# A change to a kernel

A Trainium2 kernel in Tile for eight cores. Each change is traced through the code before it is run; then its result is given, and at the end why.

## The inputs

From the reference program:

~~~python
D_MODEL = 2048
BATCH = 1
SEQ = 512
DEPTH = 1
D_MIX = D_MODEL
D_CONV = D_MIX // 2
CONV_WIDTH = 3
N_HEADS = 8
HEAD_DIM = 128
D_ATTN = N_HEADS * HEAD_DIM
N_KV_HEADS = 2
GQA_GROUP = N_HEADS // N_KV_HEADS
D_KV = N_KV_HEADS * HEAD_DIM
N_BRANCH = 3
CMP_LEN = 32
CMP_STRIDE = 16
CMP_HIDDEN = 256
SLC_LEN = 64
N_SLC = 16
WINDOW = 512
Q_BLOCK = 128
ROPE_THETA = 10000.0
D_FF = 4 * D_MODEL
EPS = 1e-6
FORCE_BONUS = 1e4
D_IN = 3 * D_CONV + D_ATTN + 2 * N_BRANCH * D_KV + N_BRANCH * N_HEADS
kernel_name = "hybrid_shortconv_nsa_adaln_block"
_drawn_inputs = setup_float32
def setup_float32(seed: int = 0) -> dict:
    key = jax.random.key(0)
    ks = jax.random.split(key, 24)
    f32 = jnp.float32
    def nrm(k, shape, s):
        return jax.random.normal(k, shape, f32) * s
    L = DEPTH
    return {
        "x": nrm(ks[0], (BATCH, SEQ, D_MODEL), 1.0),
        "c": nrm(ks[1], (BATCH, D_MODEL), 1.0),
        "w_ada": nrm(ks[2], (L, D_MODEL, 6 * D_MODEL), 0.5 * D_MODEL ** -0.5),
        "b_ada": nrm(ks[3], (L, 6 * D_MODEL), 0.02),
        "norm1_g": 1.0 + nrm(ks[4], (L, D_MODEL), 0.02),
        "w_in": nrm(ks[5], (L, D_MODEL, D_IN), D_MODEL ** -0.5),
        "conv_w": nrm(ks[6], (L, CONV_WIDTH, D_CONV), CONV_WIDTH ** -0.5),
        "conv_b": nrm(ks[7], (L, D_CONV), 0.02),
        "cmp_pe_k": nrm(ks[8], (L, CMP_LEN, HEAD_DIM), 0.1),
        "cmp_pe_v": nrm(ks[9], (L, CMP_LEN, HEAD_DIM), 0.1),
        "cmp_w1_k": nrm(ks[10], (L, CMP_LEN * HEAD_DIM, CMP_HIDDEN), (CMP_LEN * HEAD_DIM) ** -0.5),
        "cmp_w2_k": nrm(ks[11], (L, CMP_HIDDEN, HEAD_DIM), CMP_HIDDEN ** -0.5),
        "cmp_w1_v": nrm(ks[12], (L, CMP_LEN * HEAD_DIM, CMP_HIDDEN), (CMP_LEN * HEAD_DIM) ** -0.5),
        "cmp_w2_v": nrm(ks[13], (L, CMP_HIDDEN, HEAD_DIM), CMP_HIDDEN ** -0.5),
        "gnorm_conv_g": 1.0 + nrm(ks[14], (L, D_CONV), 0.02),
        "gnorm_attn_g": 1.0 + nrm(ks[15], (L, D_ATTN), 0.02),
        "w_out": nrm(ks[16], (L, D_MIX, D_MODEL), D_MIX ** -0.5),
        "norm2_g": 1.0 + nrm(ks[17], (L, D_MODEL), 0.02),
        "w_ff1": nrm(ks[18], (L, D_MODEL, D_FF), D_MODEL ** -0.5),
        "w_ff2": nrm(ks[19], (L, D_FF, D_MODEL), D_FF ** -0.5),
        "normf_g": 1.0 + nrm(ks[20], (D_MODEL,), 0.02),
    }
def setup_float32(seed=0):
    import zlib
    import numpy as np
    out = dict(_drawn_inputs(seed))
    spreads = {}
    factors = {'norm1_g': 7.133,
     'conv_b': 191.53,
     'cmp_pe_k': 8.0,
     'cmp_pe_v': 13.234,
     'gnorm_conv_g': 112.316,
     'gnorm_attn_g': 109.901,
     'norm2_g': 18.091,
     'normf_g': 24.011}
    for name, (base, spread) in spreads.items():
        noise = np.random.default_rng([zlib.crc32(name.encode()), seed]).standard_normal(out[name].shape)
        drawn = base * np.exp(spread * noise) if base else spread * noise
        out[name] = __import__('jax').numpy.asarray(drawn.astype(out[name].dtype))
    for name, factor in factors.items():
        out[name] = (out[name] * factor).astype(out[name].dtype)
    return out
def setup_inputs():
    return {k: jnp.asarray(v).astype(jnp.bfloat16) for k, v in setup_float32(0).items()}
~~~

## The kernel

This version passes the check below. Parts that the changes do not touch are left out, as marked.

~~~python
import numpy as np
import ml_dtypes
import concourse.bass as bass
from concourse import mybir
BF = mybir.dt.bfloat16
F32 = mybir.dt.float32
FP = mybir.dt.float16
ALU = mybir.AluOpType
ACT = mybir.ActivationFunctionType
AX = mybir.AxisListType
EPS = 1e-6
ALL = [list(range(8))]
EIGHT = ("core_a", "core_b", "hbm")
def input_shard_spec():
    return {
        "norm1_g": (None, EIGHT),
        "norm2_g": (None, EIGHT),
        "conv_w": (None, None, EIGHT),
        "conv_b": (None, EIGHT),
        "gnorm_conv_g": (None, EIGHT),
        "gnorm_attn_g": (None, EIGHT),
        "normf_g": (EIGHT,),
# ... lines 23 to 47 left out
def kernel(tc, ins, outs):
    nc = tc.nc
    V, S, G, P, SP = nc.vector, nc.scalar, nc.gpsimd, nc.tensor, nc.sync
    out = outs[0]
    ET = mybir.EngineType
# ... lines 53 to 66 left out
    def spd(after=None, **kw):
        d = SP.dma_start(**kw)
        prev = after or (last[-1] if last else None)
        if prev is not None:
            tc.add_manual_dep(
                d.ins, prev.ins.name,
                mybir.DependencyInfo(mybir.DependencyClass.NoSync, mybir.DependencyReason.SCHED_ONLY),
                reason="issue order",
            )
        last.append(d)
        return d
    def wload(o, i, depth=3):
        ins_ = spd(out=o, in_=i)
        if len(chain) >= depth:
            tc.add_manual_dep(
                ins_.ins,
                chain[-depth].ins.name,
                mybir.DependencyInfo(mybir.DependencyClass.Sync, mybir.DependencyReason.DATA),
                reason="dma depth",
            )
        chain.append(ins_)
        return ins_
    def hold(load, until):
        tc.add_manual_dep(
            load.ins, until.ins.name,
            mybir.DependencyInfo(mybir.DependencyClass.Sync, mybir.DependencyReason.DATA),
            reason="exchange first",
        )
    pending = []
    def fill(ns):
        t = 0
        while pending and t < ns:
            try:
                t += next(pending[0])
            except StopIteration:
                pending.pop(0)
    def drain(gen):
        if gen in pending:
            while pending[0] is not gen:
                fill(1)
            while pending and pending[0] is gen:
                fill(1)
    with (
# ... lines 110 to 112 left out
    ):
        def ps(tag, shape, dt=F32):
            n = {"mm": 2, "s": 3, "t": 2, "o": 1}[tag]
            return PS.tile(shape, dt, tag=tag, bufs=n, name="ps_" + tag)
        ident = K.tile([128, 128], BF, name="ident")
        idf = K.tile([128, 128], F32, name="idf")
        cc = K.tile([128, 2], F32, name="cc")
        mhalf = K.tile([128, 4], F32, name="mhalf")
        ones = K.tile([128, 1], BF, name="ones")
        epsb = K.tile([128, 1], F32, name="epsb")
        wff1 = K.tile([128, 16, 1024], BF, name="wff1")
        vec = K.tile([128, 40], F32, name="vec")
        xo = K.tile([128, 4, 256], BF, name="xo")
        g12 = K.tile([128, 2, 256], BF, name="g12")
        nfB = K.tile([128, 256], F32, name="nfB")
        m2 = K.tile([128, 4], F32, name="m2")
        e1 = K.tile([128, 8, 4], F32, name="e1")
        hb = K.tile([128, 4 * 8 * 259], BF, name="hb")
        hT = hb[:, 0:8192].bitcast(FP).rearrange("p (k t) -> p k t", k=16)
        h2T = hb[:].rearrange("p (c r f) -> p c r f", c=4, r=8)
        h2p = [K.tile([128, 259], BF, name=f"h2p{c}") for c in range(4)]
        x1b = [K.tile([128, 256], BF, name=f"x1b{c}") for c in range(4)]
        g2c = K.tile([128, 2], FP, name="g2c")
        sc = K.tile([128, 16], FP, name="sc")
        jk2 = K.tile([128, 256], BF, name="jk2")
        r2B = K.tile([128, 4, 128], F32, name="r2B")
        r2s = K.tile([128, 2, 2, 2], BF, name="r2s")
# ... lines 140 to 144 left out
        def rsq(o, ss, scale, tmp, eng=V):
            eng.tensor_scalar(out=tmp, in0=ss, scalar1=scale, scalar2=EPS, op0=ALU.mult, op1=ALU.add)
            G.tensor_tensor(out=o, in0=tmp, in1=mhalf[:, 0 : o.shape[-1]], op=ALU.pow)
        with tc.sbuf_pool(name="early", bufs=1) as E, tc.sbuf_pool(name="wk", bufs=2) as W:
            tab = E.tile([128, 1280], FP, name="tab")
            msk = E.tile([128, 256], BF, name="msk")
# ... lines 151 to 154 left out
            ycA = [E.tile([128, 8, 258], BF, name=f"ycA{h}") for h in range(2)]
            yaA = [E.tile([128, 8, 129], BF, name=f"yaA{c}") for c in range(4)]
            wgA = E.tile([128, 8, 48], BF, name="wgA")
            kvA = E.tile([128, 8, 512], FP, name="kvA")
            hidA = E.tile([128, 8, 62], BF, name="hidA")
            gA = E.tile([128, 8, 3], F32, name="gA")
            xnA = E.tile([128, 4, 8, 256], FP, tag="b16", bufs=2, name="xnA")
# ... lines 162 to 169 left out
            def ag(o, i, pat="R p f -> S p R f", a2a=False):
                s = sem.pop(0)
                kw = dict(rearrange=pat) if a2a else dict(repeat=pat)
                inc = cc1.remote_dma_broadcast_einops(o, i, remote_sem=s, **kw)
                cc1.wait_inc(s, inc, acquire=[o])
            crow = E.tile([16, 128], BF, name="crow")
            rows1 = E.tile([15, 128], BF, name="rows1")
            V.memset(rows1[:], 1.0)
            sel = E.tile([15, 4], BF, name="sel")
            rowsP = E.tile([16, 128], BF, name="rowsP")
            rows3 = E.tile([10, 128], BF, name="rows3")
            ada1 = E.tile([128, 16, 2, 256], BF, tag="b16", bufs=2, name="ada")
            xs = E.tile([128, 2, 512], BF, name="xs")
            xnS = E.tile([128, 2, 512], FP, name="xnS")
            pairF = E.tile([128, 128], F32, name="pairF")
# ... lines 185 to 188 left out
            warm = E.tile([128, 4], F32, name="warm")
# ... lines 190 to 196 left out
            def f1load(mp, depth, khs=(0, 1)):
                for kh in khs:
                    wff1_.append(wload(
                        wff1[:, 8 * kh : 8 * kh + 8, 256 * mp : 256 * mp + 256],
                        f1src[:, 8 * kh : 8 * kh + 8, 256 * mp : 256 * mp + 256],
                        depth=depth,
                    ))
# ... lines 204 to 208 left out
            def ada_load(t, js):
                ls_ = []
                for kh in range(2):
                    for n, j in js:
                        w_ = wload(
                            t[:, 8 * kh : 8 * kh + 8, n, :],
                            asrc[:, 8 * kh : 8 * kh + 8, j, bass.ds(pidS * 256, 256)],
                        )
                        ls_.append(w_)
                return ls_
            ada_load(ada1, [(0, 0), (1, 1)])
            wgp = E.tile([128, 2, 24], BF, name="wgp")
# ... lines 221 to 225 left out
            wkv = E.tile([128, 16, 256], BF, tag="w8", bufs=2, name="wkv")
# ... lines 227 to 231 left out
            wqc = [E.tile([128, 16, 128], BF, tag="wqc", bufs=4, name=f"wqc{n}") for n in range(4)]
# ... lines 233 to 237 left out
            def needs(inst, key):
                for d in cond_a[key]:
                    tc.add_manual_dep(
                        inst.ins, d.ins.name,
                        mybir.DependencyInfo(mybir.DependencyClass.Sync, mybir.DependencyReason.DATA),
                        reason="loaded under a condition",
                    )
            def either(key, out_, k_, v_):
                a_ = spd(out=out_, in_=k_, cond=isk)
                b_ = spd(after=last[-2], out=out_, in_=v_, cond=isv)
                cond_a.setdefault(key, []).append(a_)
                tc.declare_no_dep(b_.ins, a_.ins, reason="only one of the two runs")
            spd(out=msk[:], in_=d_msk[:, 0:256])
            either("pe", rowsP[:], ins["cmp_pe_k"][0, :, :], ins["cmp_pe_v"][0, :, :])
            cw1 = E.tile([128, 16, 256], BF, tag="w8", bufs=2, name="cw1")
# ... lines 253 to 276 left out
            cw2 = E.tile([128, 2, 2, 128], BF, name="cw2")
            for n, nm in enumerate(("cmp_w2_k", "cmp_w2_v")):
                spd(out=cw2[:, n, :, :], in_=ins[nm][0, :, :].rearrange("(p t) n -> p t n", p=128))
            ada2 = E.tile([128, 16, 1, 256], BF, tag="b16", bufs=2, name="ada2")
            ada_load(ada2, [(0, 2)])
            wout = E.tile([128, 16, 256], BF, tag="w8", bufs=2, name="wout")
# ... lines 283 to 285 left out
            ada3 = E.tile([128, 16, 2, 256], BF, tag="b16", bufs=2, name="ada3")
# ... lines 287 to 294 left out
            def b_of(j):
                return vec[:, j : j + 7 : 6]
            def gemv(t, pg, ns=(0, 1), lhs=None, start=True):
                lhs = lhs or (lambda kt, n, h: t[:, kt, n, h * 128 : (h + 1) * 128])
                w = pg.shape[-1]
                for kh in range(2):
                    for n in ns:
                        for kt in range(8 * kh, 8 * kh + 8):
                            for h in range(2):
                                P.matmul(
                                    pg[:, 2 * (n - ns[0]) + h, :],
                                    lhsT=lhs(kt, n, h),
                                    rhs=sc[:, kt : kt + 1].to_broadcast([128, w]),
                                    start=(start and kt == 0 and n == ns[0] and h == 0),
                                    stop=(kt == 15 and n == ns[-1] and h == 1),
                                )
                                yield 33
            def steps(g, n=1000):
                for _ in range(n):
                    if next(g, None) is None:
                        return
            jk = E.tile([128, 2, 512], BF, tag="jkz", name="jk")
            sab = E.tile([128, 2], F32, name="sab")
            rr = E.tile([128, 1], F32, name="rr")
            tmp1 = E.tile([128, 1], F32, name="tmp1")
# ... lines 320 to 341 left out
            cT = E.tile([128, 16], F32, name="cT")
            V.tensor_copy(cT[:], pc[:])
            th = E.tile([128, 16], F32, name="th")
# ... lines 345 to 356 left out
            dg = E.tile([128, 128], FP, name="dg")
            V.tensor_scalar(out=dg[:], in0=ident[:], scalar1=rr[:], scalar2=None, op0=ALU.mult)
            for q in range(2):
                pt = ps("mm", [128, 4, 128])
                for k in range(4):
                    P.matmul(
# ... lines 363 to 370 left out
            def xpiece(g):
                ag(xnA[:, g, :, :], xnS[:, g % 2, 256 * (g // 2) : 256 * (g // 2) + 256])
            xpiece(0)
            pv = ps("t", [128, 15], BF)
            P.transpose(pv[:], rows1[:], ident[0:15, 0:15])
            V.tensor_copy(vec[:, 0:14], pv[:, 0:14])
            pg = ps("t", [128, 4, 1])
            e1p = E.tile([128, 4], F32, name="e1p")
            P.matmul(pg[:, :, 0], lhsT=rows1[:], rhs=sel[:], start=True, stop=False)
            steps(gemv(ada1, pg, start=False))
            e1done = V.tensor_tensor(out=e1p[:, 0:2], in0=pg[:, 2:4, 0], in1=vec[:, 12:14], op=ALU.mult)
            V.tensor_copy(e1p[:, 2:4], pg[:, 0:2, 0])
            hold(wkv_[1], e1done)
# ... lines 384 to 400 left out
            ckv = E.tile([128, 512], FP, tag="c1", name="ckv")
            skv = E.tile([128, 512], FP, tag="c2", name="skv")
            V.tensor_scalar(out=ckv[:], in0=cosT, scalar1=cc[:, 0:1], scalar2=cc[:, 1:2], op0=ALU.mult, op1=ALU.add)
            V.tensor_scalar(out=skv[:], in0=sinT, scalar1=cc[:, 0:1], scalar2=None, op0=ALU.mult)
            def projg(w, pm, k0=0, k1=16):
                for kt in range(k0, k1):
                    P.matmul(pm[:], lhsT=w(kt), rhs=hT[:, kt, :], start=(kt == 0), stop=(kt == 15))
                    yield 263
            def rope1(pm, scale):
                u = W.tile([128, 512], FP, name="u")
                S.activation(u[:], pm[:], ACT.Copy, scale=scale)
                return u
            def rope2(u, co, si, dst):
                pr = ps("t", [128, 512])
                P.matmul(pr[:], lhsT=rotM, rhs=u[:], start=True, stop=True)
                a = W.tile([128, 512], FP, bufs=1, name="ra")
                b = W.tile([128, 512], FP, bufs=1, name="rb")
                V.tensor_tensor(out=a[:], in0=u[:], in1=co, op=ALU.mult)
                V.tensor_tensor(out=b[:], in0=pr[:], in1=si, op=ALU.mult)
                return V.tensor_tensor(out=dst, in0=a[:], in1=b[:], op=ALU.add)
            kvS = E.tile([128, 8, 512], FP, name="kvS")
            pm0 = ps("mm", [128, 512])
            pm1 = ps("mm", [128, 512])
            for k in range(4):
                steps(projg(lambda kt: wkv[:, kt, 0:128], pm0, 4 * k, 4 * k + 4))
# ... lines 426 to 432 left out
            u1_ = rope1(pm1, 1.0)
            pmq = ps("mm", [128, 512])
            gq = projg(lambda kt: wqc[0][:, kt, :], pmq)
            steps(gq, 3)
# ... lines 437 to 442 left out
            Gt = E.tile([128, 2, 2, 32], FP, name="Gt")
            G.memset(Gt[:], 0.0)
            kvc = E.tile([128, 3, 512], FP, name="kvc")
# ... lines 446 to 452 left out
            def vec2():
                pv3 = ps("t", [128, 10], BF)
                P.transpose(pv3[:], rows3[:], ident[0:10, 0:10])
                V.tensor_copy(vec[:, 14:24], pv3[:])
            pgt = ps("o", [128, 24])
            for kt in range(16):
# ... lines 459 to 463 left out
            gS = E.tile([128, 8, 3], F32, name="gS")
            S.activation(gS[:].rearrange("p r n -> p (r n)"), pgt[:], ACT.Tanh, scale=0.5)
            ag(gA[:], gS[:], "R p S f -> S p R f", a2a=True)
            hidS = E.tile([128, 8, 62], BF, name="hidS")
            phs = []
            def hid_m(t):
                ph = ps("s", [128, 93])
                for l in range(16):
                    mm = P.matmul(
                        ph[:].rearrange("p (g j) -> p g j", g=3),
                        lhsT=cw1[:, l, t:256:2], rhs=kvc[:, :, l : l + 481 : 16],
                        start=(l == 0), stop=(l == 15),
                    )
                    if t == 0 and l == 0:
                        needs(mm, "cw1")
                phs.append(ph)
            def hid_v(t):
                ph = phs[t]
                pec = E.tile([128, 1], F32, name=f"pec{t}")
                V.tensor_copy(pec[:], ph[:, 62:63])
                for g in range(2):
                    V.tensor_scalar(
                        out=hidS[:, 4 * g : 4 * g + 4, 31 * t : 31 * t + 31],
                        in0=ph[:, 31 * g : 31 * g + 31].unsqueeze(1).to_broadcast([128, 4, 31]),
                        scalar1=pec[:], scalar2=None, op0=ALU.add,
                    )
            hid_m(0)
            qT = E.tile([128, 512], FP, name="qT")
# ... lines 492 to 494 left out
            gate = E.tile([128, 4, 3], F32, name="gate")
            hid_v(1)
            ag(hidA[:], hidS[:], "R p S f -> S p R f", a2a=True)
            ycp = E.tile([128, 2, 258], BF, name="ycp")
            cv = {}
            def conv():
                pm = ps("mm", [128, 512])
                yield from projg(lambda kt: wqc[1][:, kt, :], pm)
                cv["uc"] = E.tile([128, 512], BF, tag="c1", name="ucs")
                S.copy(cv["uc"][:], pm[:])
                pm = ps("mm", [128, 512])
                yield from projg(lambda kt: wqc[2][:, kt, :], pm)
                cv["h"] = pm
                pm = ps("mm", [128, 512])
                yield from projg(lambda kt: wqc[3][:, kt, :], pm)
                cv["b"] = pm
            def conv1():
                vpad = E.tile([128, 514], BF, tag="c2", name="vpad")
                G.memset(vpad[:, 0:2], 0.0)
                V.tensor_tensor(out=vpad[:, 2:514], in0=cv["h"][:], in1=cv["uc"][:], op=ALU.mult)
                z = E.tile([128, 512], F32, tag="jkz", name="z")
                S.activation(z[:], vpad[:, 2:514], ACT.Identity, bias=vec[:, 19:20], scale=vec[:, 18:19])
                cv["z"], cv["v"] = z, vpad
            def conv2():
                z, vpad = cv["z"], cv["v"]
                for k in (1, 0):
                    V.scalar_tensor_tensor(
                        out=z[:], in0=vpad[:, k : k + 512], scalar=vec[:, 16 + k : 17 + k], in1=z[:],
                        op0=ALU.mult, op1=ALU.add,
                    )
            def conv3():
                z = cv["z"]
                V.tensor_tensor(out=z[:], in0=cv["b"][:], in1=z[:], op=ALU.mult)
                ysq = E.tile([128, 512], BF, tag="c1", name="ysq")
                S.activation(ysq[:], z[:], ACT.Square)
                V.tensor_scalar(
                    out=ycp[:, :, 0:256], in0=z[:].rearrange("p (h t) -> p h t", h=2), scalar1=vec[:, 20:21],
                    scalar2=None, op0=ALU.mult,
                )
                conv.ysq = ysq
            def conv_end():
                pq = ps("t", [128, 4])
                for c in range(4):
                    P.matmul(
                        pq[:, c : c + 1], lhsT=conv.ysq[:, c * 128 : (c + 1) * 128], rhs=ones[:],
                        start=True, stop=True,
                    )
                V.tensor_copy(ycp[:, :, 256:258], pq[:].rearrange("p (h c) -> p h c", h=2))
                for h in range(2):
                    ag(ycA[h][:], ycp[:, h, :])
            gcol = E.tile([128, 6], FP, name="gcol")
            def mod_g(n, tag):
                pg = ps(tag, [128, 2, 32])
                yield from gemv(ada2, pg, (n,))
                V.tensor_tensor(
                    out=gcol[:, 2 * n : 2 * n + 2], in0=pg[:, :, 0], in1=b_of(2 if n == 0 else 5), op=ALU.add
                )
            def bcast(n, dst, tag="t"):
                pb = ps(tag, [128, 256])
                for h in range(2):
                    P.matmul(
                        pb[:, h * 128 : (h + 1) * 128],
                        lhsT=gcol[:, 2 * n + h : 2 * n + h + 1].to_broadcast([128, 128]), rhs=identF,
                        start=True, stop=True,
                    )
                S.copy(dst, pb[:])
            def fold1(kh):
                V.tensor_tensor(
                    out=wout[:, 4 * kh : 4 * kh + 4, :], in0=wout[:, 4 * kh : 4 * kh + 4, :],
                    in1=g12[:, 0:1, :].to_broadcast([128, 4, 256]), op=ALU.mult,
                )
            def mod_n2():
                pg = ps("s", [128, 4, 32])
                yield from gemv(ada3, pg)
                V.tensor_tensor(out=m2[:, 2:4], in0=pg[:, 0:2, 0], in1=b_of(3), op=ALU.add)
                t2 = E.tile([128, 2], F32, name="t2")
                V.tensor_tensor(out=t2[:], in0=pg[:, 2:4, 0], in1=b_of(4), op=ALU.add)
                V.scalar_tensor_tensor(
                    out=m2[:, 0:2], in0=t2[:], scalar=1.0, in1=vec[:, 14:16], op0=ALU.add, op1=ALU.mult
                )
                S.copy(h2p[0][:, 128:258:129], m2[:, 2:4])
            g_conv, g_g1, g_n2 = conv(), mod_g(0, "o"), mod_n2()
            pending += [g_conv]
            kcT = E.tile([128, 32], FP, name="kcT")
            vcm = E.tile([32, 128], FP, name="vcm")
            def gelu():
                hx = E.tile([128, 2, 62], F32, name="hx")
                ha = E.tile([128, 2, 62], F32, name="ha")
                V.tensor_tensor(out=hx[:], in0=hidA[:, 0:4:2, :], in1=hidA[:, 1:4:2, :], op=ALU.add)
                V.tensor_tensor(out=ha[:], in0=hx[:], in1=hx[:], op=ALU.mult)
                V.scalar_tensor_tensor(
                    out=ha[:], in0=ha[:], scalar=1.0 / 0.044715, in1=hx[:], op0=ALU.add, op1=ALU.mult
                )
                S.activation(ha[:], ha[:], ACT.Tanh, scale=0.7978845608028654 * 0.044715)
                return hx, ha
            def gelu2(hx, ha):
                V.scalar_tensor_tensor(
                    out=Gt[:, :, :, 0:31], in0=ha[:].rearrange("p k (t j) -> p k t j", t=2), scalar=1.0,
                    in1=hx[:].rearrange("p k (t j) -> p k t j", t=2), op0=ALU.add, op1=ALU.mult,
                )
            def cmp2():
                pk = ps("s", [128, 2, 128])
                for t in range(2):
                    P.matmul(
                        pk[:, 0, 0:32], lhsT=cw2[:, 0, t, :], rhs=Gt[:, 0, t, :], start=(t == 0), stop=(t == 1)
                    )
                for t in range(2):
                    P.matmul(
                        pk[0:32, 1, :], lhsT=Gt[:, 1, t, :], rhs=cw2[:, 1, t, :], start=(t == 0), stop=(t == 1)
                    )
                S.activation(kcT[:], pk[:, 0, 0:32], ACT.Copy, scale=0.5)
                S.activation(vcm[:], pk[0:32, 1, :], ACT.Copy, scale=0.5)
            kT = {1: kvA[:, 4, :], 2: kvA[:, 6, :]}
            vN = {}
            for b, sl in ((1, 5), (2, 7)):
                vN[b] = E.tile([128, 4, 128], FP, name=f"vN{b}")
            def vtrans():
                for b, sl in ((1, 5), (2, 7)):
                    pt = ps("t", [128, 4, 128], FP)
                    for kb in range(4):
                        P.transpose(pt[:, kb, :], kvA[:, sl, kb * 128 : (kb + 1) * 128], identF)
                    S.copy(vN[b][:], pt[:])
            def busy(n):
                pw = ps("mm", [128, 512])
                for _ in range(n):
                    P.matmul(pw[:], lhsT=identF, rhs=tab[:, 0:512], start=True, stop=True)
            st = [dict() for _ in range(4)]
            ptc = E.tile([32, 4, 128], BF, name="ptc")
            def a_s(c):
                a_s1(c)
                a_s2(c)
            def a_s1(c):
                n = (c + 1) * 128
                d = st[c]
                qc = qT[:, c * 128 : (c + 1) * 128]
                d["nm"] = W.tile([128, 2], F32, name="nm")
                d["rs"] = W.tile([128, 2], F32, name="rs")
                d["p"], d["sp"] = {}, {}
                for b in (1, 2):
                    sp = ps("s", [128, n])
                    if n > 128:
                        P.matmul(sp[:, 0 : n - 128], lhsT=qc, rhs=kT[b][:, 0 : n - 128], start=True, stop=True)
                    P.matmul(sp[:, n - 128 : n], lhsT=qc, rhs=kT[b][:, n - 128 : n], start=True, stop=False)
                    P.matmul(sp[:, n - 128 : n], lhsT=ident[:], rhs=causal, start=False, stop=True)
                    d["sp"][b] = sp
            def a_s2(c):
                n = (c + 1) * 128
                d = st[c]
                for b in (1, 2):
                    sp = d["sp"][b]
                    V.tensor_reduce(out=d["nm"][:, b - 1 : b], in_=sp[:], axis=AX.X, op=ALU.max, negate=True)
                    pb = W.tile([128, n], BF, tag=f"pb{b}", name=f"pb{b}")
                    S.activation(
                        pb[:], sp[:], ACT.Exp, bias=d["nm"][:, b - 1 : b], accum_out=d["rs"][:, b - 1 : b]
                    )
                    d["p"][b] = pb
            def a_d(c):
                d = st[c]
                V.reciprocal(d["rs"][:], d["rs"][:])
                V.tensor_tensor(out=d["rs"][:], in0=d["rs"][:], in1=gate[:, c, 1:3], op=ALU.mult)
                d["dg"] = {}
                for b in (1, 2):
                    dg = W.tile([128, 128], BF, tag="dgw", bufs=4, name="dgw")
                    V.tensor_scalar(
                        out=dg[:], in0=ident[:], scalar1=d["rs"][:, b - 1 : b], scalar2=None, op0=ALU.mult
                    )
                    d["dg"][b] = dg
            def a_t(c):
                d = st[c]
                d["pt"] = {}
                for b in (1, 2):
                    pt = ps("t", [128, (c + 1) * 128])
                    for kb in range(c + 1):
                        P.matmul(
                            pt[:, kb * 128 : (kb + 1) * 128], lhsT=d["p"][b][:, kb * 128 : (kb + 1) * 128],
                            rhs=d["dg"][b][:], start=True, stop=True,
                        )
                    pts = E.tile([128, (c + 1) * 128], BF, name=f"pts{c}{b}")
                    if b == 1:
                        V.tensor_copy(pts[:], pt[:])
                    else:
                        S.copy(pts[:], pt[:])
                    d["pt"][b] = pts
            cm = {}
            def x_s():
                sp = ps("s", [128, 4, 32])
                for c in range(4):
                    P.matmul(
                        sp[:, c, :], lhsT=qT[:, c * 128 : (c + 1) * 128], rhs=kcT[:], start=True, stop=False
                    )
                    P.matmul(sp[:, c, :], lhsT=ident[:], rhs=cmpb[:, c, :], start=False, stop=True)
                nm = E.tile([128, 4], F32, name="nmc")
                rs = E.tile([128, 4], F32, name="rsc")
                V.tensor_reduce(out=nm[:], in_=sp[:], axis=AX.X, op=ALU.max, negate=True)
                pc_ = E.tile([128, 4, 32], BF, name="pcmp")
                for c in range(4):
                    S.activation(
                        pc_[:, c, :], sp[:, c, :], ACT.Exp, bias=nm[:, c : c + 1], accum_out=rs[:, c : c + 1]
                    )
                cm["p"], cm["rs"] = pc_, rs
            def x_d():
                rs = cm["rs"]
                V.reciprocal(rs[:], rs[:])
                V.tensor_tensor(out=rs[:], in0=rs[:], in1=gate[:, :, 0], op=ALU.mult)
                cm["dg"] = []
                for c in range(4):
                    dg = W.tile([128, 128], BF, tag="dgc", bufs=4, name="dgc")
                    V.tensor_scalar(out=dg[:], in0=ident[:], scalar1=rs[:, c : c + 1], scalar2=None, op0=ALU.mult)
                    cm["dg"].append(dg)
            def x_t():
                pt = ps("t", [32, 4, 128])
                for c in range(4):
                    P.matmul(pt[:, c, :], lhsT=cm["p"][:, c, :], rhs=cm["dg"][c][:], start=True, stop=True)
                S.copy(ptc[:], pt[:])
            def a_o(c):
                d = st[c]
                po = ps("mm" if c == 2 else "s", [128, 128])
                P.matmul(po[:], lhsT=vcm[:], rhs=ptc[:, c, :], start=True, stop=False)
                for b in (1, 2):
                    for kb in range(c + 1):
                        P.matmul(
                            po[:], lhsT=vN[b][:, kb, :], rhs=d["pt"][b][:, kb * 128 : (kb + 1) * 128],
                            start=False, stop=(b == 2 and kb == c),
                        )
                d["yap"] = W.tile([128, 129], BF, bufs=4, name="yap")
                d["sq"] = W.tile([128, 128], BF, bufs=4, name="sq")
                S.activation(d["sq"][:], po[:], ACT.Square)
                S.activation(d["yap"][:, 0:128], po[:], ACT.Copy, scale=vec[:, 21:22])
            def a_q(c):
                d = st[c]
                pq = ps("o", [128, 1])
                P.matmul(pq[:], lhsT=d["sq"][:], rhs=ones[:], start=True, stop=True)
                cp = V.tensor_copy(d["yap"][:, 128:129], pq[:])
                if c == 1:
                    hold(xo_, cp)
                ag(yaA[c][:], d["yap"][:])
            rc = E.tile([128, 4], F32, name="rc")
            sc4 = E.tile([128, 4], F32, name="sc4")
            tc4 = E.tile([128, 4], F32, name="tc4")
            ra = E.tile([128, 4], F32, name="ra1")
            sa4 = E.tile([128, 4], F32, name="sa4")
            ta4 = E.tile([128, 4], F32, name="ta4")
            def ra_of(c):
                for k in (c, c + 1):
                    V.tensor_reduce(
                        out=sa4[:, k : k + 1], in_=yaA[k][:, :, 128:129].rearrange("p r c -> p c r"),
                        axis=AX.X, op=ALU.add,
                    )
                rsq(ra[:, c : c + 2], sa4[:, c : c + 2], 1.0 / 1024, ta4[:, c : c + 2])
            def rc_of(h):
                k = slice(2 * h, 2 * h + 2)
                rd = V.tensor_reduce(
                    out=sc4[:, k], in_=ycA[h][:, :, 256:258].rearrange("p r c -> p c r"), axis=AX.X, op=ALU.add
                )
                if h == 0:
                    hold(wff1_[0], rd)
                rsq(rc[:, k], sc4[:, k], 1.0 / 1024, tc4[:, k])
            def gates():
                V.tensor_scalar(
                    out=gate[:], in0=gA[:, 0:8:2, :], scalar1=0.5, scalar2=0.5, op0=ALU.mult, op1=ALU.add,
                )
                vm = E.tile([128, 1], F32, name="vm")
                V.tensor_scalar(out=vm[:], in0=cmpb[:, 0, 0:1], scalar1=0.0, scalar2=None, op0=ALU.is_ge)
                V.tensor_tensor(out=gate[:, 0, 0:1], in0=gate[:, 0, 0:1], in1=vm[:], op=ALU.mult)
            fill(1000)
            vtrans()
            a_s(0)
            fill(1000)
            a_s(1)
            gates()
            fill(1900)
            a_d(0)
            a_t(0)
            ge = gelu()
            fill(1300)
            vec2()
            fill(300)
            a_d(1)
            gelu2(*ge)
            a_s(2)
            fill(1300)
            a_t(1)
            cmp2()
            fill(1300)
            conv1()
            x_s()
            a_d(2)
            fill(1300)
            a_t(2)
            a_s(3)
            fill(1300)
            x_d()
            a_d(3)
            steps(g_g1)
            x_t()
            conv2()
            fill(1600)
            a_t(3)
            drain(g_conv)
            bcast(0, g12[:, 0, :], "mm")
            a_o(0)
            a_o(1)
            conv3()
            steps(g_n2, 8)
            a_q(0)
            fold1(2)
            a_o(2)
            steps(g_n2, 8)
            a_q(1)
            fold1(3)
            steps(g_n2, 8)
            conv_end()
            steps(g_n2, 6)
            a_q(2)
            fold1(0)
            a_o(3)
            steps(g_n2, 16)
            fold1(1)
            def r2_of(hf, eng=V):
                s2 = K.tile([128, 2], F32, name=f"s2{hf}")
                r2 = K.tile([128, 2], F32, name=f"r2{hf}")
                part = h2T[:, 2 * hf : 2 * hf + 2, :, 258]
                if eng is V:
                    V.tensor_reduce(out=s2[:], in_=part, axis=AX.X, op=ALU.add)
                else:
                    s8 = K.tile([128, 2, 4], F32, name="s8")
                    eng.tensor_tensor(out=s8[:], in0=part[:, :, 0:4], in1=part[:, :, 4:8], op=ALU.add)
                    eng.tensor_tensor(out=s8[:, :, 0:2], in0=s8[:, :, 0:2], in1=s8[:, :, 2:4], op=ALU.add)
                    eng.tensor_tensor(out=s2[:], in0=s8[:, :, 0], in1=s8[:, :, 1], op=ALU.add)
                rsq(r2[:], s2[:], 1.0 / 2048, s2[:], eng)
                return r2
            def r2_bc(hf, r2):
                hi, lo = r2s[:, hf, 0, :], r2s[:, hf, 1, :]
                V.tensor_copy(hi, r2[:])
                V.tensor_tensor(out=lo, in0=r2[:], in1=hi, op=ALU.subtract)
                pr = ps("t", [128, 2, 128])
                for c in range(2):
                    for n, part in enumerate((hi, lo)):
                        P.matmul(
                            pr[:, c, :], lhsT=part[:, c : c + 1].to_broadcast([128, 128]), rhs=ident[:],
                            start=(n == 0), stop=(n == 1),
                        )
                S.copy(r2B[:, 2 * hf : 2 * hf + 2, :], pr[:])
            def o_a(c, mid=None):
                pw = ps("mm", [128, 256])
                for R in range(8):
                    if mid and R == 6:
                        mid()
                    P.matmul(
                        pw[:], lhsT=yaA[c][:, R, 0:128], rhs=wout[:, 8 + R, :],
                        start=(R == 0), stop=(R == 7),
                    )
                st[c]["pw"] = pw
            def o_u(c):
                u1 = W.tile([128, 256], F32, bufs=4, name="u1")
                V.scalar_tensor_tensor(
                    out=u1[:], in0=st[c]["pw"][:], scalar=ra[:, c : c + 1], in1=xo[:, c, :],
                    op0=ALU.mult, op1=ALU.add,
                )
                st[c]["u1"] = u1
            def o_c(c, mid=None):
                d = st[c]
                pw = ps("s", [128, 256])
                for R in range(8):
                    if mid and R == 7:
                        mid()
                    P.matmul(
                        pw[:], lhsT=ycA[c // 2][:, R, c % 2 * 128 : c % 2 * 128 + 128], rhs=wout[:, R, :],
                        start=(R == 0), stop=(R == 7),
                    )
                d["pc"] = pw
            def o_s(c):
                d = st[c]
                x1_ = V.scalar_tensor_tensor(
                    out=x1b[c][:], in0=d["pc"][:], scalar=rc[:, c : c + 1], in1=d["u1"][:], op0=ALU.mult, op1=ALU.add
                )
                if c == 1:
                    hold(wff1_[1], x1_)
                with nc.allow_low_precision(reason="partial sum of squares travels as bf16"):
                    S.activation(jk2[:], x1b[c][:], ACT.Square, accum_out=h2p[c][:, 258:259])
            def o_t(c):
                px = ps("t", [128, 2, 128], BF)
                for h in range(2):
                    P.transpose(px[:, h, :], x1b[c][:, h * 128 : (h + 1) * 128], ident[:])
                st[c]["px"] = px
            def o_h(c):
                px = st[c]["px"]
                for h in range(2):
                    V.tensor_scalar(
                        out=h2p[c][:, 129 * h : 129 * h + 128], in0=px[:, h, :], scalar1=m2[:, h : h + 1],
                        scalar2=None, op0=ALU.mult,
                    )
                ag(h2T[:, c, :, :], h2p[c][:])
            def f1(hf, m, pf=None, k0=0, k1=16):
                w = 129 if hf == 0 else 128
                pf = pf or ps("mm", [128, 2, w])
                for kt in range(k0, k1):
                    R, h = kt // 2, kt % 2
                    P.matmul(
                        pf[:], lhsT=wff1[:, kt, m * 128 : (m + 1) * 128],
                        rhs=h2T[:, 2 * hf : 2 * hf + 2, R, 129 * h : 129 * h + w],
                        start=(kt == 0), stop=(kt == 15),
                    )
                return pf
            o_a(0, lambda: a_q(3))
            o_a(1)
            V.tensor_copy(gcol[:, 4:6], vec[:, 22:24])
            ra_of(0)
            o_u(0)
            o_u(1)
            rc_of(0)
            steps(g_n2)
            bcast(2, nfB[:], "mm")
            o_c(0)
            o_s(0)
            o_c(1, lambda: o_t(0))
            o_s(1)
            o_h(0)
            o_a(2, lambda: o_t(1))
            o_h(1)
            ra_of(2)
            rc_of(1)
            o_u(2)
            o_a(3)
            o_u(3)
            o_c(2)
            o_s(2)
            o_c(3)
            o_s(3)
            o_t(2)
            o_h(2)
            pf00 = ps("s", [128, 2, 129])
            pf01 = ps("s", [128, 2, 129])
            for c in range(2):
                for kt in range(16):
                    for m, pf in enumerate((pf00, pf01)):
                        P.matmul(
                            pf[:, c, :], lhsT=wff1[:, kt, m * 128 : (m + 1) * 128],
                            rhs=h2T[:, c, kt // 2, 129 * (kt % 2) : 129 * (kt % 2) + 129],
                            start=(c + kt == 0), stop=(c + kt == 16),
                        )
                if c == 0:
                    r2a = r2_of(0)
                    o_t(3)
                    o_h(3)
                    r2_bc(0, r2a)
            r2b = r2_of(1, G)
            ctx1.__exit__(None, None, None)
        with tc.sbuf_pool(name="late", bufs=1) as L, tc.sbuf_pool(name="wk2", bufs=2) as W:
            ada4 = [W.tile([128, 4, 256], BF, tag="fo", bufs=4, name="ada4") for _ in range(4)]
            wff2 = L.tile([128, 64, 256], BF, name="wff2")
            f2src = ins["w_ff2"][0, :, :].rearrange("(k p) n -> p k n", p=128)
            wff2_ = []
            for q in range(8):
                w_ = wload(wff2[:, 8 * q : 8 * q + 8, :], f2src[:, 8 * q : 8 * q + 8, :], 20 if q > 4 else 3)
                wff2_.append(w_)
            ada4_ = [
                wload(ada4[k][:], asrc[:, 4 * k : 4 * k + 4, 5, bass.ds(pidS * 256, 256)], 20) for k in range(4)
            ]
            aT = [L.tile([128, 8, 8, 256], BF, name=f"aT{h}") for h in range(2)]
            fA = [L.tile([128, 8, 257], BF, name=f"fA{c}") for c in range(3)]
            fH = [L.tile([128, 8, 128], BF, name=f"fH{h}") for h in range(2)]
            ssl = L.tile([128, 2], F32, name="ssl")
            sA = L.tile([128, 8, 2], F32, name="sA")
            shw = L.tile([128, 8], F32, name="shw")
            with tc.collective(
                replica_groups=ALL, shared_outs=[t[:] for t in aT] + [t[:] for t in fA] + [t[:] for t in fH] + [sA[:]], sems=14
            ) as cc1:
                sem = list(cc1.sems)
                def ag2(o, i, pat):
                    s = sem.pop(0)
                    inc = cc1.remote_dma_broadcast_einops(o, i, remote_sem=s, repeat=pat)
                    cc1.wait_inc(s, inc, acquire=[o])
                def f1e(hf, m, pf, dst):
                    if hf == 0:
                        V.tensor_copy(shw[:, m : m + 1], pf[:, 0, 128:129])
                    t = W.tile([128, 2, 128], F32, name="t")
                    V.tensor_tensor(
                        out=t[:], in0=pf[:, :, 0:128], in1=r2B[:, 2 * hf : 2 * hf + 2, :], op=ALU.mult
                    )
                    rl = W.tile([128, 256], F32, name="rl")
                    S.activation(rl[:], t[:].rearrange("p a b -> p (a b)"), ACT.Relu, bias=shw[:, m : m + 1])
                    return V.tensor_tensor(out=dst, in0=rl[:], in1=rl[:], op=ALU.mult)
                def g2_a():
                    pg = ps("o", [128, 2, 1])
                    steps(gemv(None, pg, (0,), lambda kt, n, h: ada4[kt // 4][:, kt % 4, h * 128 : (h + 1) * 128]))
                    V.tensor_tensor(out=g2c[:], in0=pg[:, :, 0], in1=b_of(5), op=ALU.add)
                def g2_b():
                    pb = ps("o", [128, 256])
                    for h in range(2):
                        P.matmul(
                            pb[:, h * 128 : (h + 1) * 128],
                            lhsT=g2c[:, h : h + 1].to_broadcast([128, 128]), rhs=ident[:],
                            start=True, stop=True,
                        )
                    S.copy(g12[:, 1, :], pb[:])
                for hf in range(2):
                    for mp in range(4):
                        ap_ = W.tile([128, 2, 256], BF, tag="ap", bufs=8, name="ap")
                        for m in range(2):
                            if hf + mp == 0:
                                pf = (pf00, pf01)[m]
                            else:
                                pf = f1(hf, 2 * mp + m)
                            if hf == 0 and mp == 3 and m == 1:
                                r2_bc(1, r2b)
                            ev = f1e(hf, 2 * mp + m, pf, ap_[:, m, :])
                        if (hf, mp) == (0, 3):
                            hold(wff2_[5], ev)
                        ag2(
                            aT[hf][:, :, 2 * mp : 2 * mp + 2, :].rearrange("p r m t -> p r (m t)"),
                            ap_[:].rearrange("p m t -> p (m t)"), "R p f -> S p R f",
                        )
                def ff2(c, lo, n, rhs=None):
                    hf, off = c // 2, (c % 2) * 128
                    pf = ps("mm", [128, n])
                    order = [(R, m) for R in range(8) for m in range(8)]
                    if c == 2:
                        order.sort(key=lambda i: i[1])
                    if rhs:
                        P.matmul(pf[:], lhsT=ident[:], rhs=x1b[c][:, lo : lo + n], start=True, stop=False)
                    for R, m in order:
                        if c == 1 and (R, m) == (1, 0):
                            g2_a()
                        if c == 1 and (R, m) == (2, 0):
                            g2_b()
                        P.matmul(
                            pf[:], lhsT=aT[hf][:, R, m, off : off + 128],
                            rhs=rhs(R, m) if rhs else wff2[:, 8 * R + m, lo : lo + n],
                            start=(R + m == 0 and not rhs), stop=(R + m == 14),
                        )
                    return pf
                def scaled(R):
                    V.tensor_tensor(
                        out=aT[0][:, R, :, 0:128], in0=wff2[:, 8 * R : 8 * R + 8, 128:256],
                        in1=g12[:, 1:2, 128:256].to_broadcast([128, 8, 128]), op=ALU.mult,
                    )
                def resid(c, pf, lo, n, fp, ss):
                    tt = W.tile([128, n], F32, name=f"tt{n}")
                    V.tensor_tensor(out=tt[:], in0=pf[:], in1=g12[:, 1, lo : lo + n], op=ALU.mult)
                    V.tensor_tensor(out=tt[:], in0=tt[:], in1=x1b[c][:, lo : lo + n], op=ALU.add)
                    jk3 = W.tile([128, n], BF, name=f"jk3{n}")
                    with nc.allow_low_precision(reason="partial sum of squares travels as bf16"):
                        S.activation(jk3[:], tt[:], ACT.Square, accum_out=ss)
                    V.tensor_tensor(out=fp, in0=tt[:], in1=nfB[:, lo : lo + n], op=ALU.mult)
                def rfac(src):
                    sf = W.tile([128, 1], F32, name="sf")
                    rf = W.tile([128, 1], F32, name="rf")
                    V.tensor_reduce(out=sf[:], in_=src, axis=AX.XY, op=ALU.add)
                    S.activation(sf[:], sf[:], ACT.Sqrt, bias=epsb[:], scale=1.0 / 2048)
                    V.reciprocal(rf[:], sf[:])
                    return rf
                def store(c, q, fo):
                    return (SP, S)[q].dma_start(
                        out=out[0, c * 128 : (c + 1) * 128, 1024 * q : 1024 * q + 1024],
                        in_=fo.rearrange("p r f -> p (r f)"),
                    )
                def send(c, pf):
                    fp = W.tile([128, 257], BF, name="fp")
                    resid(c, pf, 0, 256, fp[:, 0:256], fp[:, 256:257])
                    ag2(fA[c][:], fp[:], "R p f -> S p R f")
                def final(c):
                    rf = rfac(fA[c][:, :, 256:257])
                    fos = []
                    for q in range(2):
                        fo = W.tile([128, 4, 256], BF, tag="fo", bufs=4, name="fo")
                        V.tensor_scalar(
                            out=fo[:], in0=fA[c][:, 4 * q : 4 * q + 4, 0:256], scalar1=rf[:], scalar2=None,
                            op0=ALU.mult,
                        )
                        fos.append(fo)
                    return fos
                def stores(c, fos):
                    return [store(c, q, fos[q][:]) for q in range(2)]
                fps = W.tile([128, 2, 128], BF, name="fps")
                fol = W.tile([128, 8, 256], BF, bufs=1, name="fol")
                pf0 = ff2(0, 0, 256)
                pf1 = ff2(1, 0, 256)
                send(0, pf0)
                send(1, pf1)
                for R in range(2):
                    scaled(R)
                stores(0, final(0))
                stores(1, final(1))
                for R in range(2, 8):
                    scaled(R)
                send(2, ff2(2, 0, 256))
                pf = ff2(3, 0, 128)
                stores(2, final(2))
                resid(3, pf, 0, 128, fps[:, 0, :], ssl[:, 0:1])
                ag2(fH[0][:], fps[:, 0, :], "R p f -> S p R f")
                pf = ff2(3, 128, 128, lambda R, m: aT[0][:, R, m, 0:128])
                jk3 = W.tile([128, 128], BF, name="jk3128")
                S.activation(jk3[:], pf[:], ACT.Square, accum_out=ssl[:, 1:2])
                V.tensor_tensor(out=fps[:, 1, :], in0=pf[:], in1=nfB[:, 128:256], op=ALU.mult)
                ag2(sA[:], ssl[:], "R p f -> S p R f")
                ag2(fH[1][:], fps[:, 1, :], "R p f -> S p R f")
                rf = rfac(sA[:])
                def fin(h, q0, q1, eng=V):
                    o_, i_ = fol[:, q0:q1, 128 * h : 128 * h + 128], fH[h][:, q0:q1, :]
                    if eng is S:
                        S.activation(o_, i_, ACT.Copy, scale=rf[:])
                    else:
                        V.tensor_scalar(out=o_, in0=i_, scalar1=rf[:], scalar2=None, op0=ALU.mult)
                fin(0, 0, 2)
                fin(1, 0, 2)
                fin(0, 2, 8, S)
                fin(1, 2, 8)
                for eng, q0, q1 in ((SP, 0, 2), (SP, 2, 8)):
                    eng.dma_start(
                        out=out[0, 384:512, 256 * q0 : 256 * q1], in_=fol[:, q0:q1, :].rearrange("p r f -> p (r f)")
                    )
~~~

## The check

Each version is built for the chip and then run in the instruction-level simulator with its race detector on. The run must end, and the outputs must be finite and agree with the reference within bounds. A version can fail by a data race, a semaphore race, a deadlock, NaN or inf, wrong values, a read of memory that it has not written, or a refusal by the build. The simulator fills memory that was never written with NaN and refuses most reads of bytes that still belong to an earlier tile. Tile gives a tile its slot at its first write; tiles of one tag take their slots in the order in which the code first writes them, while other ready work may be reordered; a deadlock over slots is found when the kernel is built. The race detector takes semaphore waits and drains, with what follows from them, as order. Queue order serves between TensorE's matmuls and transposes, except in the row-tile case below; on another engine it does not order a compute instruction's write after an earlier compute instruction's read, whatever the distance. It also counts as data races, when nothing orders them, two engines on one PSUM bank and 32-partition quadrant, reads included; two matmuls from different row tiles of one tiling mode into one bank and quadrant; and two Pool instructions in which different Q7 cores both read or both write the same 16 partitions, the cores being counted from each operand's start partition. A wait on an engine's compute instruction covers its earlier compute instructions. Most reads of SBUF or PSUM bytes last written under another tensor's name are refused, padding included.

## Change 1, to the kernel above

~~~diff
--- before.py
+++ after.py
@@ -896,6 +896,7 @@
                         start=(kt == 0), stop=(kt == 15),
                     )
                 return pf
+            bcast(2, nfB[:], "t")
             o_a(0, lambda: a_q(3))
             o_a(1)
             V.tensor_copy(gcol[:, 4:6], vec[:, 22:24])
@@ -904,7 +905,6 @@
             o_u(1)
             rc_of(0)
             steps(g_n2)
-            bcast(2, nfB[:], "mm")
             o_c(0)
             o_s(0)
             o_c(1, lambda: o_t(0))
@@ -927,6 +927,8 @@
             pf01 = ps("s", [128, 2, 129])
             for c in range(2):
                 for kt in range(16):
+                    if c == 1 and kt == 12:
+                        r2_bc(0, r2a)
                     for m, pf in enumerate((pf00, pf01)):
                         P.matmul(
                             pf[:, c, :], lhsT=wff1[:, kt, m * 128 : (m + 1) * 128],
@@ -937,7 +939,6 @@
                     r2a = r2_of(0)
                     o_t(3)
                     o_h(3)
-                    r2_bc(0, r2a)
             r2b = r2_of(1, G)
             ctx1.__exit__(None, None, None)
         with tc.sbuf_pool(name="late", bufs=1) as L, tc.sbuf_pool(name="wk2", bufs=2) as W:
~~~

### Trace

1. The hunks in order.
 - Hunk 1 adds `bcast(2, nfB[:], "t")` before `o_a(0, lambda: a_q(3))`. It takes a PSUM tile of tag "t" (two slots), reads `gcol[:, 4:5]` and `gcol[:, 5:6]`, and writes `nfB`.
 - Hunk 2 removes `bcast(2, nfB[:], "mm")` from after `steps(g_n2)`, so one "mm" tile fewer is taken there.
 - Hunk 3 adds `r2_bc(0, r2a)` at `c == 1 and kt == 12` of the `pf00`/`pf01` loop. It touches a "t" tile, `r2s[:, 0]` and `r2B[:, 0:2]`.
 - Hunk 4 removes `r2_bc(0, r2a)` from the end of trip c = 0.

2. Hunk 1, the operands. With n = 2, `lhsT=gcol[:, 2 * n + h : 2 * n + h + 1]` gives column 4 for h = 0 and column 5 for h = 1. Each is broadcast to [128, 128], FP, against `identF`. The outputs are `pb[:, 0:128]` and `pb[:, 128:256]` in fp32, 1 KiB of one bank, each with `start=True, stop=True`. The shapes and memories are legal.

3. Hunk 1, the source bytes. Who writes `gcol[:, 4:6]` before this call? The tile is created by `gcol = E.tile([128, 6], FP, name="gcol")`, and every line after that to the end of the pool is printed. The writers are:
 - `mod_g`, which writes `gcol[:, 2 * n : 2 * n + 2]`. Its only instance is `mod_g(0, "o")`, giving columns 0 and 1, driven by `steps(g_g1)`.
 - `V.tensor_copy(gcol[:, 4:6], vec[:, 22:24])`, giving columns 4 and 5.
 No `mod_g(2, ...)` exists, and nothing clears the whole tile.

4. Place of that second writer. In the changed code the sequence is `bcast(2, nfB[:], "t")`, `o_a(0, ...)`, `o_a(1)`, `V.tensor_copy(gcol[:, 4:6], ...)`. The copy used to precede the broadcast by many lines; now it comes after. Could reordering by Tile put the copy first? Dependencies are taken in the traced order: the matmul reads the columns, then the copy writes them. That is a write after a read, so the copy is made to wait for the matmuls. The order is fixed the wrong way round on every schedule.

5. What the read meets. `gcol` has its slot already, from the first write by `mod_g(0)`, and `bcast(0, ...)` has read columns 0 and 1. So there is a slot, but bytes 8 to 11 of each partition's row were not written under the name `gcol`. If fresh, they hold the simulator's NaN fill; if some earlier tile had them, the read is refused. The neighbouring columns do not help, since each matmul reads its one column. The finding is a read of unwritten bytes by the first added matmul.

6. Its reach. The two matmuls would carry NaN into `pb`, `S.copy(dst, pb[:])` into `nfB`, and `resid` multiplies by `nfB[:, lo : lo + n]`, so every output row would be NaN if the run got that far. Values in `vec[:, 22:24]` are ready from `vec2()` but never reach `nfB`, as no later `bcast(2, ...)` remains.

7. Hunk 1, the "t" slot. Earlier "t" tiles here end with `conv_end`'s `pq`, which is released by `V.tensor_copy(ycp[:, :, 256:258], ...)`. The next one is `o_t(0)`. The new `pb` is freed by its own `S.copy`, which depends only on its matmuls, so no cycle of slots arises.

8. Hunk 2, "mm". Does dropping a tile upset the rotation? `o_a(0)` and `o_a(1)` hold two slots until `o_u(0)` and `o_u(1)`; `o_a(2)` then takes a freed one directly. That loosens the order.

9. Hunk 3, the accumulation. At c = 1, kt = 12 the groups in `pf00` and `pf01` are open in two "s" banks. `r2_bc` opens its groups in a "t" bank. By the Trainium skill's page on PSUM, `first_mm` clears bits only in the bank and quadrants of its own output, so both open sums survive. Within `pr`, each c has n = 0 starting and n = 1 adding before the next c starts, so clearing the bits there loses nothing.

10. Hunks 3 and 4, order and values. `r2a` is made at the end of c = 0, before kt = 12 of c = 1. The "t" tile of `o_t(3)` is drained by `o_h(3)`, emitted earlier. `r2B[:, 0:2]` is first read by `f1e(0, ...)`, after the loop. Trips c = 1, kt = 0, 12 and 15 keep their `start`/`stop` flags, with `stop` at c + kt = 16, which is kt = 15. Nothing fails here.

11. Weighing. Hunks 2 to 4 hold. The read of `gcol[:, 4:6]` before its only writer is certain and precedes any output, and the NaN downstream is its consequence. The forecast is a failure by a read of never-written memory; a report as NaN on the way is the nearest alternative.

Verdict before the run: it reads memory that it has not written, or goes out of bounds (chance of passing: 2 in 100).

### Result

The version read memory that it had not written, or went out of bounds.

~~~text
concourse.bass_interp.WorkerFailure: Worker process crashed during simulation: 1 (exit code 1), 2 (exit code 1), 3 (exit code 1), 4 (exit code 1), 6 (exit code 1), 7 (exit code 1), 8 (exit code 1)
Worker 1 raised RuntimeError: Attempt to read data for sbuf tensor gcol_555 (id: 96) accessed memory that's uninitialized
(The other workers' errors are in this exception's `raised`, and on stderr.)
~~~

## Trying a fix

Steps 3 to 5 found this: worker 1 names `gcol_555`, the tile whose columns 4 and 5 the added `bcast(2, nfB[:], "t")` reads too early. The repair moves their only writer, `V.tensor_copy(gcol[:, 4:6], vec[:, 22:24])`, before it and keeps the early broadcast.

~~~diff
--- before.py
+++ after.py
@@ -897,8 +897,8 @@
                     )
                 return pf
+            V.tensor_copy(gcol[:, 4:6], vec[:, 22:24])
             bcast(2, nfB[:], "t")
             o_a(0, lambda: a_q(3))
             o_a(1)
-            V.tensor_copy(gcol[:, 4:6], vec[:, 22:24])
             ra_of(0)
             o_u(0)
~~~

`vec2()` filled `vec[:, 22:24]` long before, so the copy has its source, and the matmuls now wait for it as a read after a write. No tile is added: the "t" slot of `pb` is freed by its own `S.copy`, as step 7 found. The remaining risk is a second fault, hidden so far, in the moved `r2_bc(0, r2a)`; its bank, operands and flags hold by steps 9 and 10, so a pass is likely. Chance of passing: 93 in 100.

The patched version passed the check.

The run confirms that with the copy ahead of the early broadcast `nfB` comes out right, and that no second fault lay behind the first; the patched version was not run on a chip. The patch cures the fault: the one order it adds, the broadcast's matmuls after the copy, is the order the values need. Both moves of the change stay, and no tile is added. The moved `r2_bc(0, r2a)` passed only together with the rest.

## Why change 1 failed

The deciding rule is the check's: no read of memory that the version has not written. Before the change the copy into `gcol[:, 4:6]` stood ahead of `bcast(2, nfB[:], "mm")` in program order, and that alone protected the matmuls.

A chip would be harmed too (not run): the code orders the read first, so `nfB` would be built from leftover bytes, and `resid` multiplies by it.

The trace in hindsight. Steps 3 and 4 decided it, and both hold. Step 5's bytes 8 to 11 recount correctly (two fp16 columns from column 4). It left open whether the bytes were fresh or an earlier tile's. The message calls them uninitialized for `gcol`; in both cases nothing had written them under that name. The closures in steps 7 to 10 agree with the patched version, which passed with the "t" broadcast ahead of `o_a(0, lambda: a_q(3))` and with the moved `r2_bc`. The deciding steps did not rest on left-out lines: every line from the creation of `gcol` to the end of its pool is printed.

To carry over. When a call that reads a column range of a shared tile is moved earlier, find the writer of exactly those columns and check that it still comes first in program order; writes to other columns of the tile do not cover them.
